# A change to a kernel

A Trainium2 kernel in raw Bass. Each change is traced through the code before it is run; then its result is given, and at the end why.

## The inputs

From the reference program:

~~~python
D_MODEL = 2048
BATCH = 1
SEQ = 256
DEPTH = 1
D_MIX = D_MODEL
HG_DK = 128
HG_DV = 128
HG_WIDTH = D_MIX // 2
HG_HEADS = HG_WIDTH // HG_DV
HG_QK = HG_HEADS * HG_DK
GDN_DK = 128
GDN_DV = 128
GDN_WIDTH = D_MIX - HG_WIDTH
GDN_HEADS = GDN_WIDTH // GDN_DV
GDN_QK = GDN_HEADS * GDN_DK
CONV_K = 4
CHUNK = 64
D_FF = 4 * D_MODEL
N_MOD = 6
EPS = 1e-6
HG_COLS = 2 * HG_QK + 2 * HG_WIDTH
GDN_CONV_CH = 2 * GDN_QK + GDN_WIDTH
GDN_COLS = GDN_CONV_CH + GDN_WIDTH + 2 * GDN_HEADS
IN_COLS = HG_COLS + GDN_COLS
D_CONV = D_MODEL // 2
CONV_WIDTH = 3
N_HEADS = 16
N_KV_HEADS = 4
HEAD_DIM = 64
D_ATTN = N_HEADS * HEAD_DIM
D_KV = N_KV_HEADS * HEAD_DIM
WINDOW = 128
BLOCK = 128
ROPE_THETA = 10000.0
N_BRANCH = 2
D_FF_2 = 5632
SPLIT_SIZES = (D_CONV, D_CONV, D_CONV, D_ATTN, D_KV, D_KV, D_MODEL, D_MODEL)
SPLIT_POINTS = tuple(int(p) for p in np.cumsum(SPLIT_SIZES)[:-1])
D_IN_PROJ = int(sum(SPLIT_SIZES))
_drawn_inputs = setup_inputs
def setup_inputs(seed=0):
    out = dict(first_inputs(seed))
    for name, value in second_inputs(seed + 1).items():
        if name != "x":
            out[name + "_2"] = value
    return out
def setup_inputs(seed=0):
    import zlib
    import numpy as np
    out = dict(_drawn_inputs(seed))
    spreads = {}
    factors = {'post_mix_norm': 2.689,
     'pre_ffn_norm': 2.752,
     'post_ffn_norm': 2.962,
     'hg_norm': 3.445,
     'gdn_norm': 4.327,
     'norm_mix_g_2': 3.163,
     'b_gate_2': 8.0,
     'sink_logits_2': 64.0,
     'norm_ffn_g_2': 15.54,
     'ffn_conv_b_2': 15.13,
     'norm_final_g_2': 7.946}
    for name, (base, spread) in spreads.items():
        noise = np.random.default_rng([zlib.crc32(name.encode()), seed]).standard_normal(out[name].shape)
        drawn = base * np.exp(spread * noise) if base else spread * noise
        out[name] = __import__('jax').numpy.asarray(drawn.astype(out[name].dtype))
    for name, factor in factors.items():
        out[name] = (out[name] * factor).astype(out[name].dtype)
    return out
~~~

## The kernel

This version passes the check below. Parts that the changes do not touch are left out, as marked.

~~~python
from contextlib import ExitStack
import numpy as np
import concourse.bass as bass
from concourse import mybir
F32 = mybir.dt.float32
F32R = mybir.dt.float32r
U32 = mybir.dt.uint32
ALU = mybir.AluOpType
ACT = mybir.ActivationFunctionType
AX = mybir.AxisListType
P = 128
SEQ = 256
NT = SEQ // P
D = 2048
KT = D // P
CH = 512
# ... lines 17 to 22 stand in the diff
UN = GH * NT
LEVELS = 7
EPS = 1e-6
LOWEST = -87.0
FF1 = 4 * D
FF2 = 5632
AH, AKV, AD = 16, 4, 64
# ... lines 30 to 69 left out
GEMM = {}
_g = 0
for _name, _n in SECTIONS:
    GEMM[_name] = _g
    _g += _n
STEPS = GEMM["ffn"]
# ... lines 76 to 82 stand in the diff
          (("gdn", 1, "v"), HG_COLS + 2048 + CH, 1), (("gdn", 1, "gate"), HG_COLS + 3072 + CH, 2),
# ... lines 84 to 86 left out
BUFFER = {_name: _b for _name, _c, _b in CHUNKS}
KEPT = {_x[0]: (_n % 2, _n // 2 + 1) for _n, _x in enumerate(CHUNKS)}
def ada_steps():
    early = [9, 9, 10, 11, 13, 14, 14, 15, 16, 19, 20, 20, 21, 22, 22, 23, 24, 24, 25, 26, 26]
    late = [29, 29, 30, 30, 31, 31, 32, 33, 34, 36, 36]
    second = FIRST + GDN_STAGES
# ... lines 93 to 99 stand in the diff
ADA_AT = {n: [k for k in range(len(ADA_STEP)) if ADA_STEP[k] == n] for n in range(STEPS)}
# ... lines 101 to 108 left out
SECOND = ([("in", _c, 8) for _name, _c in IN2] + [("za", 0, 8), ("zb", 0, 8), ("za", 1, 8), ("zb", 1, 8), ("oa", 0, 4), ("oo", 0, 4)]
          + [("za", 2, 8), ("zb", 2, 8), ("oa", 1, 4), ("oo", 1, 4), ("za", 3, 8), ("zb", 3, 8), ("oa", 2, 4), ("oo", 2, 4),
             ("oa", 3, 4), ("oo", 3, 4)] + [("mix", _n, 8) for _n in range(4)])
TWO_STEPS = sum(_n for _x, _c, _n in SECOND)
TWO_AT, TWO_END, CHUNK_AT = [], {}, {}
for _k, (_x, _c, _n) in enumerate(SECOND):
# ... lines 115 to 120 stand in the diff
TILE = {}
# ... lines 122 to 142 left out
USES = {}
_u = [0, 0, 0]
for _name, _n in [("win", (8, 8, 0)), ("out", (4, 4, 0)), ("ffn", (33, 32, 15)),
                  ("two", (15, 14, 0)), ("ffn2", (33, 22, 11))]:
    USES[_name] = list(_u)
    _u = [a + b for a, b in zip(_u, _n)]
def two_blocks(nc, ins, consts, out, probe=None):
    a = ins
    with ExitStack() as ctx:
        def sem(name):
            return ctx.enter_context(nc.semaphore(name))
# ... lines 154 to 156 left out
        def at(name, shape, kb, dt=F32):
            n = 4 * int(np.prod(shape))
            assert kb * KB + n <= 207 * KB, (name, kb, n)
            return nc.alloc_sbuf_tensor_at(name, [P] + list(shape), dt, offset=BASE + int(kb * KB))
# ... lines 161 to 164 left out
        op_a = [at("op_a_hi", [KT, SEQ], 48, F32R), at("op_a_lo", [KT, SEQ], 64, F32R)]
# ... lines 166 to 172 left out
        X = at("X", [NT, D], 125)
        acc = at("acc", [2, D], 141)
        ada_raw = at("ada_raw", [2, 2 * CH], 125)
        acc_w = at("acc_w", [D], 133)
        chunks = [at(f"chunk{n}", [NT, CH], 141 + 4 * n) for n in range(5)]
        ada_raw_f = at("ada_raw_f", [2, 2 * CH], 80)
        gate_rows_f = at("gate_rows_f", [2, D], 88)
        acc_f = at("acc_f", [D], 141)
        XN = at("XN", [NT, D], 157)
        H32 = at("H32", [2, 4, SEQ], 173)
# ... lines 183 to 188 stand in the diff
        Y = at("Y", [NT, D], 189)
# ... lines 190 to 199 left out
        proj2 = at("proj2", [NT, 9 * CH], 141)
        at_t = [at(f"at_t{n}", [UN, P], 177 + 4 * n) for n in range(7)]
        op_c = [at("op_c_hi", [KT, SEQ], 141, F32R), at("op_c_lo", [KT, SEQ], 157, F32R)]
        z_t = [[at(f"z{x}{n}", [NT, CH], 177 + 8 * n + 4 * k) for k, x in enumerate("ab")] for n in range(2)]
# ... lines 204 to 210 stand in the diff
        fin_norm = at("fin_norm", [D], 141)
# ... lines 212 to 215 left out
        def col(name):
            for r, tile in enumerate(ROW_TILES):
                k = 0
                for what, n in tile:
                    if what == name:
                        return cols[:, r, k:k + n]
                    k += n
            raise KeyError(name)
        used = [0]
        def tiny(n):
            used[0] += n
            assert used[0] <= 256
# ... lines 228 to 234 stand in the diff
        gsm = at("gsm", [256], 205)
# ... lines 236 to 247 left out
        def pair(n):
            return bank[:, 2 * n:2 * n + 2, :]
        def side(n):
            return (n + (n >= TILE[("op1", 0, "t0")]) + (n >= TILE[("op3", 0, "t0")])) % 2
        def half(n):
            return bank[:, 6:8, :] if side(n) == 0 else bank[:, 4:6, :]
        def flat(n):
            return half(n).rearrange("p b n -> p (b n)")
        loaded = sem("loaded")
        rows_zeroed = sem("rows_zeroed")
        x_landed = sem("x_landed")
# ... lines 259 to 267 stand in the diff
        w_used = sem("w_used")
        taken = [sem(f"pair{n}_taken") for n in range(3)]
# ... lines 270 to 280 left out
        norm_src = sem("norm_src")
        rms_raw = sem("rms_raw")
        xn_ready = sem("xn_ready")
# ... lines 284 to 289 stand in the diff
            "ge", "gate", "sq", "ss", "rs", "on", "o", "hi", "lo")}
# ... lines 291 to 295 left out
        ff = {n: sem("ff_" + n) for n in ("act", "made", "hi", "lo", "zero")}
        att = {n: sem("att_" + n) for n in ("cv", "conv", "m", "hi", "lo", "kr", "qr", "kt", "qt", "s", "mx", "p", "pt",
# ... lines 298 to 304 stand in the diff
                self.eng, self.s, self.n = eng, s, 0
            def link(self, ins):
                ins.then_inc(self.s, 1)
                self.n += 1
                self.eng.wait_ge(self.s, self.n)
            def mark(self, ins):
                ins.then_inc(self.s, 1)
                self.n += 1
# ... lines 313 to 319 stand in the diff
                pass
            else:
                act.wait_ge(w_used, g + gj - RAW + 1)
            nc.scalar.activation(w_hi[:, gj % RAW], raw[:, j % RAW], ACT.Copy).then_inc(hi_ready, 1)
        def split_lo(dve, g, gj, j):
            dve.wait_ge(hi_ready, g + gj + 1)
            nc.vector.tensor_tensor(w_lo[:, gj % RAW], raw[:, j % RAW], w_hi[:, gj % RAW].bitcast(F32),
                                    ALU.subtract).then_inc(lo_ready, 1)
# ... lines 328 to 345 left out
        def chunk(pe, g, gj, op, kts, where, kt0=0):
# ... lines 347 to 361 left out
        KP = KT // PK
# ... lines 363 to 370 left out
        def two_uses(k):
            return USES["two"][k % 2] + k // 2
# ... lines 373 to 375 left out
        o_out = out[0].rearrange("(t p) d -> p t d", p=P)
# ... lines 377 to 392 left out
        ADA_BASE = 4 * KT
# ... lines 394 to 404 left out
        def _(sp):
# ... lines 406 to 434 left out
            for n in range(STEPS):
# ... lines 436 to 443 left out
                if n == HG_FIRST + GROUPS * HG_STAGES + 2:
                    sp.wait_ge(hg["lo"], GROUPS)
                    sp.dma_start(gate_rows[:, 0], bcast(a["b_ada"][0, 2 * D:3 * D], D)).then_inc(late, 16)
                    sp.dma_start(gate_rows[:, 1], bcast(a["post_mix_norm"][0], D)).then_inc(late, 16)
# ... lines 448 to 454 stand in the diff
            for k in range(a0, a0 + 2):
# ... lines 456 to 501 left out
            sp.dma_start(fin_norm[:], bcast(a["norm_final_g_2"], D)).then_inc(late, 16)
# ... lines 503 to 512 stand in the diff
            def tile_free(n):
                if reader[side(n)] is not None:
                    pe.wait_ge(*reader[side(n)])
# ... lines 516 to 518 left out
            def units(n, fn, s, value, count=UN):
                tile_free(n)
                for u in range(count):
                    mm = fn(u, flat(n)[:, u * P:(u + 1) * P])
                tile_done(mm, n, s, value)
            def turned(o, src):
                return nc.tensor.transpose(o, src, ident)
# ... lines 526 to 541 left out
            pe.wait_ge(ada_used, 2 * KT)
# ... lines 543 to 559 stand in the diff
            QE, KE = [QE0, QE1], [KE0, KE1]
# ... lines 561 to 723 left out
            def gate_sums(name, q, src, ada, done):
                pe.wait_ge(ada_used, ada)
                for h in range(2):
                    n = TILE[(name, 0, q + str(h))]
                    tile_free(n)
                    for b in range(2):
                        mm = mul(half(n)[:, b], ones[:], src[:, (2 * h + b) * CH:(2 * h + b + 1) * CH])
                    tile_done(mm, n, gt_ready, done + h)
# ... lines 732 to 745 left out
            for n in range(STEPS):
# ... lines 747 to 753 left out
                else:
# ... lines 755 to 757 left out
                    if k == 0 and c % 4 == 0:
                        s = gd if c < 4 else hg
                        pe.wait_ge(s["hi"], GROUPS)
                        pe.wait_ge(s["lo"], GROUPS)
# ... lines 762 to 768 stand in the diff
# ... lines 769 to 774 left out
            def up_turning(g, where, turn):
                for j in range(KP):
# ... lines 777 to 785 stand in the diff
                        between()
                    pe.wait_ge(taken[x], u_ff[x] + 2 * i + c // 2 + (x == 0))
                    chunk(pe, g, gj + 2 * c, of(hid), 4, pair(x))
# ... lines 789 to 796 left out
            down(0, g0 + 8, KP, lambda: turn_hidden(1))
# ... lines 798 to 805 stand in the diff
# ... lines 806 to 870 left out
            for n in range(TWO_STEPS):
# ... lines 872 to 880 left out
                elif x == "mix":
                    op = of(op_c)
                    if c == 0:
                        pe.wait_ge(gate["lo"], j // 2 + 1)
                else:
                    op = of(op_a)
# ... lines 887 to 896 stand in the diff
# ... lines 897 to 939 left out
        def _(act):
            st = Steps(act, act_step)
            def take(n):
                act.wait_ge(made, n + 1)
            def f(dst, src, func, s=None, **kw):
                ins = nc.scalar.activation(dst, src, func, **kw)
                return ins if s is None else ins.then_inc(s, 1)
# ... lines 947 to 959 left out
            def rms(src, junk, *waits):
                for w in waits:
                    act.wait_ge(*w)
                for t in range(NT):
                    st.link(f(junk[:], src[:, t], ACT.Square, accum_out=sq_sum[:, t:t + 1]))
                st.link(f(r_a, sq_sum, ACT.Ln, scale=1.0 / D, bias=eps))
                f(rstd, r_a, ACT.Exp, rms_raw, scale=-0.5)
            def round_rows(k, g):
# ... lines 968 to 975 stand in the diff
            f(ab_hi[:], ab_raw[:], ACT.Copy, gd["ab_hi"])
# ... lines 977 to 1148 left out
            def keep(c):
# ... lines 1150 to 1152 left out
                f(chunks[CHUNKS[c][2]][:], pair(c % 2), ACT.Copy, taken[c % 2])
# ... lines 1154 to 1171 stand in the diff
                    split_hi(act, s, k, g, k)
                    if k in hooks:
                        hooks[k]()
# ... lines 1175 to 1182 left out
            def round_hidden(i, g):
                act.wait_ge(ff["made"], i + 1)
# ... lines 1185 to 1191 stand in the diff
                if first:
                    hooks[2] = lambda: relu_up(0, g0)
                hi_pieces(s0 - 8 + 16 * i, g, 16, hooks)
# ... lines 1195 to 1205 stand in the diff
                yield
# ... lines 1207 to 1242 left out
            def stages():
# ... lines 1244 to 1248 left out
                yield from conv_stages()
# ... lines 1250 to 1256 stand in the diff
                act.wait_ge(taken[k % 2], two_uses(k) + 1)
                f(z[:], z[:], ACT.Sigmoid, gate["e"])
# ... lines 1259 to 1269 stand in the diff
                    keep_in(k)
                k = TWO_END.get(n - 2)
                if k is not None and SECOND[k][0] in ("za", "zb"):
                    gate_sigmoid(k)
# ... lines 1274 to 1289 stand in the diff
                    act.wait_ge(f2["lo"], i)
                f(sga[:], cva[:], ACT.Silu, f2["e"])
            def round_hidden2(i, g, op=hid2):
                act.wait_ge(f2["h"], i + 1)
# ... lines 1294 to 1300 stand in the diff
                         19: lambda: take_up(i, 1, g + 16), 20: lambda: silu_up(i)}
# ... lines 1302 to 1309 left out
                ffn2_turn(i)
# ... lines 1311 to 1317 stand in the diff
            st = Steps(dve, dve_step)
            def take(n):
                dve.wait_ge(made, n + 1)
# ... lines 1321 to 1324 left out
            def tt(out_, x, y, op, s=None):
                ins = v.tensor_tensor(out_, x, y, op)
                return ins if s is None else ins.then_inc(s, 1)
# ... lines 1328 to 1346 left out
            def add_ada(kt, src, dst, first=False):
                if first:
                    v.tensor_scalar(dst, src, kt, None, ALU.mult).then_inc(ada_used, 1)
                else:
# ... lines 1351 to 1376 stand in the diff
                    n = TILE[(name, 0, f"t{q}")]
                    take(n)
                    if q >= 2:
                        dve.wait_ge(op_lo, 4 * k + q - 1)
# ... lines 1381 to 1396 stand in the diff
                kt, q = n % KT, n // KT
# ... lines 1398 to 1653 left out
            def gate_row(name, q, dst, rows_, landed_late):
                dve.wait_ge(late, landed_late)
                for h in range(2):
                    n = TILE[(name, 0, q + str(h))]
                    take(n)
                    part = slice(1024 * h, 1024 * (h + 1))
# ... lines 1660 to 1665 stand in the diff
# ... lines 1666 to 1669 left out
                for g in range(GROUPS):
# ... lines 1671 to 1677 stand in the diff
                dve.wait_ge(taken[c % 2], USES["out"][c % 2] + c // 2)
# ... lines 1679 to 1709 stand in the diff
                tt(dst[:, :, CH * c:CH * (c + 1)], dst[:, :, CH * c:CH * (c + 1)], pair(x), ALU.add, taken[x])
            def low_hidden(i):
                dve.wait_ge(ff["hi"], i + 1)
                tt(hid[1][:].rearrange("p k n -> p (k n)"), flat(0), hid[0][:].rearrange("p k n -> p (k n)").bitcast(F32),
                   ALU.subtract, ff["lo"])
            s0, g0 = GEMM["ffn"], GEMM["ffn"]
            lows(g0, KP, {}, 2)
# ... lines 1717 to 1723 stand in the diff
# ... lines 1724 to 1738 left out
# ... lines 1739 to 1751 stand in the diff
                k = CHUNK_AT[("in", c)]
                dve.wait_ge(taken[k % 2], two_uses(k) + 1)
# ... lines 1754 to 1856 left out
                    tt(part[1], tile(M), part[0].bitcast(F32), ALU.subtract, att["lo"])
# ... lines 1858 to 1865 left out
            def gate_in(k, x, n):
                y = int(x == "zb")
# ... lines 1868 to 1875 stand in the diff
                            .index(("zb" if y else "za", n)))
                dve.wait_ge(gate["made"], n)
# ... lines 1878 to 1898 left out
# ... lines 1899 to 1912 stand in the diff
# ... lines 1913 to 1921 left out
                for j in range(4):
                    ins = v.scalar_tensor_tensor(out=dst[:, j, 1:], in0=src[:, j, :SEQ - 1], scalar=at_(taps_f[0], j),
# ... lines 1924 to 1926 left out
                for j in range(4):
                    ins = v.scalar_tensor_tensor(out=dst[:, j, :SEQ - 1], in0=src[:, j, 1:], scalar=at_(taps_f[2], j),
# ... lines 1929 to 1938 left out
            def ffn2_turn(i, first=False):
# ... lines 1940 to 1948 left out
                else:
# ... lines 1950 to 1969 stand in the diff
# ... lines 1970 to 2018 left out
    arrays, ins = {}, {}
# ... lines 2020 to 2022 left out
        ins[name] = nc.dram_tensor(f"in_{name}", x.shape, mybir.dt.from_np(x.dtype), kind="ExternalInput").ap()
# ... lines 2024 to 2029 left out
~~~

## The check

Each version is built for the chip and then run in the instruction-level simulator with its race detector on. The run must end, and the outputs must be finite and agree with the reference within bounds. A version can fail by a data race, a semaphore race, a deadlock, NaN or inf, wrong values, a read of memory that it has not written, or a refusal by the build. The simulator fills memory that was never written with NaN and refuses most reads of bytes that still belong to an earlier tile.

## Change 1, to the kernel above

~~~diff
--- before.py
+++ after.py
@@ -17,6 +17,7 @@
 PK = 2
 RAW = 4
 EARLY = 8
+EARLY_USES = 4
 HEADS = 8
 GH = 4
 GROUPS = HEADS // GH
@@ -76,7 +77,7 @@
 FIRST = 27
 GDN_STAGES, HG_STAGES = 37, 19
 HG_FIRST = FIRST + GROUPS * GDN_STAGES
-GT_STEP = STEPS - 2
+GT_STEP = STEPS - 11
 CHUNKS = [(("gdn", 0, "q"), HG_COLS, 0), (("gdn", 0, "k"), HG_COLS + 1024, 1), (("gdn", 0, "v"), HG_COLS + 2048, 2),
           (("gdn", 0, "gate"), HG_COLS + 3072, 3),
           (("gdn", 1, "q"), HG_COLS + CH, 4), (("gdn", 1, "k"), HG_COLS + 1024 + CH, 0),
@@ -93,7 +94,7 @@
     shift = [2 * n + 2 for n in range(11)] + [FIRST + k for k in early]
     scale = [FIRST + k for k in late] + [second + k for k in early]
     gate = ([second + k for k in late] + [HG_FIRST + HG_STAGES * g + k for g in range(GROUPS) for k in (0, 0, 11, 14, 15, 16, 18)]
-            + [HG_FIRST + GROUPS * HG_STAGES + k for k in (1, 3, 5, 8, 11, 13, 15)])
+            + [HG_FIRST + GROUPS * HG_STAGES + k for k in (0, 1, 3, 4, 6, 7, 8)])
     assert len(shift) == len(scale) == len(gate) == 2 * KT
     return shift + scale + gate
 ADA_STEP = ada_steps()
@@ -115,6 +116,7 @@
     TWO_AT += [(_k, _j) for _j in range(_n)]
     TWO_END[len(TWO_AT) - 1] = _k
     CHUNK_AT[(_x, _c)] = _k
+SECOND_LAST = len(SECOND) - 1
 ATT_STEP = 25
 CONV_STEP = 74
 TURN_STEP = {_n + 4: SECOND[_k][1] for _n, _k in TWO_END.items() if SECOND[_k][0] == "oo"}
@@ -183,6 +185,9 @@
         X_T = at("X_T", [KT, SEQ], 173)
         junk = at("junk", [D], 64)
         junk_y = at("junk_y", [D], 149)
+        junk_2 = at("junk_2", [CH], 177)
+        junk_3 = at("junk_3", [CH], 185)
+        XO = at("XO", [NT, D], 189)
         Y1 = at("Y1", [NT, D], 48)
         X0 = at("X0", [NT, D], 64)
         gate_rows = at("gate_rows", [2, D], 173)
@@ -204,7 +209,7 @@
         ma = at("ma", [2, NT, CH], 197)
         gbias = [at(f"gbias{n}", [2, CH], 193 - 20 * n) for n in range(2)]
         hid2 = [at("hid2_hi", [4, SEQ], 157, F32R), at("hid2_lo", [4, SEQ], 161, F32R)]
-        hid2_end = [at("hid2_end_hi", [4, SEQ], 185, F32R), at("hid2_end_lo", [4, SEQ], 189, F32R)]
+        hid2_end = [at("hid2_end_hi", [4, SEQ], 149, F32R), at("hid2_end_lo", [4, SEQ], 153, F32R)]
         up_a, up_g = at("up_a", [NT, CH], 165), at("up_g", [NT, CH], 169)
         cva, cvg = at("cva", [4, SEQ], 173), at("cvg", [4, SEQ], 177)
         sga = at("sga", [4, SEQ], 181)
@@ -228,7 +233,8 @@
             return small[:, used[0] - n:used[0]]
         c_act, scale_m, shift_m, scale_f, shift_f = (tiny(KT) for _ in range(5))
         lb, one_lb, tmp16 = tiny(HEADS), tiny(HEADS), tiny(KT)
-        sq_sum, rstd, r_a, r_ms, r_b, r_n = (tiny(NT) for _ in range(6))
+        sq_sum, rstd, r_a, r_ms, r_b, r_n, r_two, r_three = (tiny(NT) for _ in range(8))
+        parts = tiny(4 * NT).rearrange("p (t c) -> p t c", t=NT)
         eps = tiny(1)
         hsum, hrstd = tiny(UN), tiny(UN)
         k_mx, k_nm, k_sum, k_es, k_rd = (tiny(8) for _ in range(5))
@@ -259,9 +265,9 @@
         late = sem("late")
         ab_landed = sem("ab_landed")
         landed = [sem(f"landed{n}") for n in range(RAW)]
-        early_landed = [sem(f"early_landed{n}") for n in range(EARLY)]
+        ada_landed = [sem(f"ada_landed{n}") for n in range(2)]
+        early_landed = landed[:2] + ada_landed + [sem(f"early_landed{n}") for n in range(4, EARLY)]
         xt_ready = sem("xt_ready")
-        ada_landed = [sem(f"ada_landed{n}") for n in range(2)]
         ada_used = sem("ada_used")
         hi_ready = sem("hi_ready")
         lo_ready = sem("lo_ready")
@@ -284,6 +290,9 @@
         h32_ready = sem("h32_ready")
         op_hi = sem("op_hi")
         op_lo = sem("op_lo")
+        sq_part = sem("sq_part")
+        sq_ready = sem("sq_ready")
+        r_ready = sem("r_ready")
         stored = sem("stored")
         hg = {n: sem("hg_" + n) for n in (
             "zero", "q", "e", "f", "lf", "d", "exp", "qe", "ke", "pred", "kd", "kde", "qde", "kh", "qd", "kht", "s1",
@@ -298,7 +307,7 @@
                                             "es", "pv")}
         gate = {n: sem("gate_" + n) for n in ("e", "m", "made", "hi", "lo")}
         f2 = {n: sem("f2_" + n) for n in ("made", "cva", "cvg", "e", "h", "hi", "lo", "sum")}
-        fin = {n: sem("fin_" + n) for n in ("out",)}
+        fin = {n: sem("fin_" + n) for n in ("out", "rest")}
         block = ctx.enter_context(nc.Block())
         class Steps:
             def __init__(self, eng, s):
@@ -313,7 +322,7 @@
             def wait(self):
                 self.eng.wait_ge(self.s, self.n)
         def raw_landed(eng, s, j):
-            eng.wait_ge(landed[j % RAW], 4 * (s + j - j % RAW) + 16)
+            eng.wait_ge(landed[j % RAW], (16 * EARLY_USES if j % RAW < 2 else 0) + 4 * (s + j - j % RAW) + 16)
         def split_hi(act, s, j, g, gj):
             raw_landed(act, s, j)
             if isinstance(g, int) and g + gj < RAW:
@@ -448,7 +457,7 @@
             s, g = GEMM["ffn"], GEMM["ffn"]
             for k in range(KP):
                 load_w("ffn", s, g, k, w_piece(w_ff1, PK * k, 0))
-            sp.wait_ge(norm_src, 1)
+            sp.wait_ge(norm_src, NT)
             sp.dma_start(gate_rows_f[:, 0], bcast(a["b_ada"][0, 5 * D:6 * D], D)).then_inc(late, 16)
             sp.dma_start(gate_rows_f[:, 1], bcast(a["post_ffn_norm"][0], D)).then_inc(late, 16)
             a0 = 3 * 2 * KT
@@ -503,10 +512,12 @@
             for c in range(4):
                 for k in range(2):
                     load_w("ffn2", s + 256, g + 256, 2 * c + k, w_piece(w_dn, FF2 // P - 4 + PK * k, CH * c))
-            for t in range(NT):
-                sp.wait_ge(fin["out"], t + 1)
-                sp.dma_start(o_out[:, t], XN[:, t]).then_inc(stored, 16)
-            sp.wait_ge(stored, 16 * NT)
+            for h in range(2):
+                for t, s in ((0, fin["out"]), (1, fin["rest"])):
+                    part = slice(D // 2 * h, D // 2 * (h + 1))
+                    sp.wait_ge(s, h + 1)
+                    sp.dma_start(o_out[:, t, part], XO[:, t, part]).then_inc(stored, 16)
+            sp.wait_ge(stored, 16 * 2 * NT)
         @block.tensor
         def _(pe):
             reader = [None, None]
@@ -543,17 +554,22 @@
             column_sums(TILE[("mod", 0, "sh")], acc[:, 0], 1)
             pe.wait_ge(ada_used, 4 * KT)
             column_sums(TILE[("mod", 0, "sc")], acc[:, 1], 2)
-            def turn_rows(name, k):
-                pe.wait_ge(xn_ready, 2 * k + 2)
-                for q in range(4):
-                    n = TILE[(name, 0, f"t{q}")]
-                    units(n, lambda u, o: turned(o, XN[:, u % NT, (4 * q + u // NT) * P:(4 * q + u // NT + 1) * P]),
-                          h32_ready, 4 * k + q + 1)
+            def turn_normed(q):
+                pe.wait_ge(xn_ready, 3 + q)
+                n = TILE[("op1", 0, f"t{q}")]
+                units(n, lambda u, o: turned(o, XN[:, u % NT, (4 * q + u // NT) * P:(4 * q + u // NT + 1) * P]),
+                      h32_ready, 4 + q + 1)
+            def turn_rows(k, q):
+                n = TILE[(f"op{k}", 0, f"t{q}")]
+                units(n, lambda u, o: turned(o, X[:, u % NT, (4 * q + u // NT) * P:(4 * q + u // NT + 1) * P]),
+                      op_lo, 4 * k + q + 1)
             def first_chunk(g, where, k):
-                if k != 2:
-                    assert side(TILE[(f"op{k}", 0, "t2")]) == 1
-                    pe.wait_ge(h32_ready, 4 * k + 3)
+                assert side(TILE[(f"op{k}", 0, "t2")]) == 1
+                pe.wait_ge(*((h32_ready, 7) if k == 1 else (op_lo, 15)))
                 for j in range(KP):
+                    if k == 3 and j == 2:
+                        pe.wait_ge(taken[SECOND_LAST % 2], two_uses(SECOND_LAST) + 1)
+                        turn_rows(3, 3)
                     pe.wait_ge(op_lo, 4 * k + j // 2 + 1)
                     piece(pe, g, j, *of(op_a), PK * j, where, j == 0, j == KP - 1)
             Q, K, B, D0, D1, QE0, QE1, KE0, KE1, A = hg_t
@@ -762,7 +778,8 @@
                     piece(pe, 0, n, *of_b(8 if c < 4 else 0), PK * k, pair(c % 2), k == 0, k == 3)
                 next(stage, None)
             next(stage, None)
-            turn_rows("op1", 1)
+            for q in range(4):
+                turn_normed(q)
             u_ff = USES["ffn"]
             def turn_block(src, s):
                 for kt in range(4):
@@ -777,9 +794,11 @@
                     piece(pe, g, j, *of(op_a), PK * j, where, j == 0, j == KP - 1)
                     if j == 3:
                         turn()
-            def down(i, g, gj, between=None):
+            def down(i, g, gj, between=None, begin=None):
                 pe.wait_ge(ff["hi"], i + 1)
                 pe.wait_ge(ff["lo"], i + 1)
+                if begin:
+                    begin()
                 for c in range(4):
                     x = (c + 1) % 2
                     if c == 2 and between:
@@ -798,8 +817,10 @@
             with pe.Fori(2, FF1 // CH) as i:
                 up(i, g0 - 8 + 16 * i)
                 down(i - 1, g0 - 8 + 16 * i, KP, lambda: turn_hidden(i))
-            down(FF1 // CH - 1, g0 + 248, 0, lambda: gate_sums("gt2", "f", acc_f, ADA_BASE + 8 * KT, 3))
-            turn_rows("op2", 2)
+            down(FF1 // CH - 1, g0 + 248, 0, begin=lambda: gate_sums("gt2", "f", acc_f, ADA_BASE + 8 * KT, 3))
+            for q in range(2):
+                pe.wait_ge(norm_src, NT + q + 1)
+                turn_rows(2, q)
             S, KR, PT, QTs, KTs = at_t[0:2], at_t[2], at_t[2:4], at_t[4:6], at_t[6]
             def attention_stages():
                 yield
@@ -887,10 +908,16 @@
                     if k == 0:
                         pe.wait_ge(op_lo, 8 + j // 2 + 1)
                 piece(pe, GEMM["two"], n, *op, PK * j, pair(k % 2), j == 0, j == pieces - 1)
+                if n in (1, 3):
+                    pe.wait_ge(norm_src, NT + 3 + n // 2)
+                    turn_rows(2, 2 + n // 2)
+                if TWO_END.get(n - 2, 0) and SECOND[TWO_END[n - 2]][0] == "mix":
+                    c = SECOND[TWO_END[n - 2]][1]
+                    pe.wait_ge(taken[TWO_END[n - 2] % 2], two_uses(TWO_END[n - 2]) + 1)
+                    turn_rows(3, c)
                 if n in TURN_STEP:
                     turn_mixed(TURN_STEP[n])
                 next(stage, None)
-            turn_rows("op3", 3)
             u_f2 = USES["ffn2"]
             def up2(i, g, turn=None):
                 pe.wait_ge(taken[2], u_f2[2] + i)
@@ -968,8 +995,27 @@
                 for q in range(4):
                     act.wait_ge(h32_ready, 4 * k + q + 1)
                     f(op_a[0][:, 4 * q:4 * q + 4], X_T[:, 4 * q:4 * q + 4] if k == 0 else H32[:, q % 2], ACT.Copy, op_hi)
-                    if k or q < 3:
+                    if k == 0 and q < 3:
                         split_hi(act, g, q, g, q)
+            squared = [0]
+            def squares(src, c, into):
+                part = slice(CH * c, CH * (c + 1))
+                if squared[0]:
+                    act.wait_ge(sq_part, squared[0])
+                st.link(f(into[:, 0:CH], src[:, 0, part], ACT.Square, accum_out=parts[:, 0, c:c + 1]))
+                f(into[:, 0:CH], src[:, 1, part], ACT.Square, sq_part, accum_out=parts[:, 1, c:c + 1])
+                squared[0] += 1
+            def root(n):
+                act.wait_ge(sq_ready, n)
+                st.link(f(r_a, sq_sum, ACT.Ln, scale=1.0 / D, bias=eps))
+                f(rstd, r_a, ACT.Exp, rms_raw, scale=-0.5)
+            def scaled_hi(k, q, gain):
+                n = TILE[(f"op{k}", 0, f"t{q}")]
+                take(n)
+                for kt in range(4):
+                    x = 4 * q + kt
+                    ins = f(op_a[0][:, x], flat(n)[:, kt * SEQ:(kt + 1) * SEQ], ACT.Copy, scale=gain[:, x:x + 1])
+                ins.then_inc(op_hi, 1)
             act.wait_ge(ones_set, 1)
             rms(X, junk, (x_landed, 16))
             act.wait_ge(ab_landed, 16)
@@ -1154,18 +1200,28 @@
             def keep_out(c):
                 act.wait_ge(w_used, GEMM["out"] + 4 * (c + 1))
                 f(Y1[:, :, CH * c:CH * (c + 1)], pair(c % 2), ACT.Copy, taken[c % 2])
+            def squares_out(c):
+                act.wait_ge(hg["lo"], GROUPS)
+                act.wait_ge(taken[c % 2], USES["out"][c % 2] + 3 + c // 2)
+                squares(Y1, c, junk_y)
             stage = stages()
             for n in range(STEPS):
-                if n + 3 < STEPS:
-                    split_hi(act, 0, n + 3, 0, n + 3)
+                split_hi(act, 0, n + 3, 0, n + 3)
                 if n % KP == 1 and KP < n <= GEMM["out"] + KP:
                     keep(n // KP - 1)
                 if n >= GEMM["out"] and (n - GEMM["out"] - 5) % 4 == 0 and 0 <= (n - GEMM["out"] - 5) // 4 < 4:
                     keep_out((n - GEMM["out"] - 5) // 4)
                 next(stage, None)
+                if n in (STEPS - 10, STEPS - 6, STEPS - 2):
+                    squares_out((n - STEPS + 10) // 4)
             u = USES["ffn"]
-            rms(Y1, junk_y, (taken[0], u[0]), (taken[1], u[1]))
-            rms(X, junk, (norm_src, 1))
+            squares_out(3)
+            root(1)
+            for t in range(NT):
+                act.wait_ge(norm_src, t + 1)
+                st.link(f(junk_y[:], X[:, t], ACT.Square, accum_out=sq_sum[:, t:t + 1]))
+            st.link(f(r_a, sq_sum, ACT.Ln, scale=1.0 / D, bias=eps))
+            f(rstd, r_a, ACT.Exp, rms_raw, scale=-0.5)
             round_rows(1, GEMM["ffn"])
             def hi_pieces(s, g, n, hooks, first=0):
                 for k in range(first, n):
@@ -1185,7 +1241,7 @@
                 act.wait_ge(w_used, g)
                 f(hid[0][:].rearrange("p k n -> p (k n)"), flat(0), ACT.Copy, ff["hi"])
             s0, g0 = GEMM["ffn"], GEMM["ffn"]
-            hi_pieces(s0, g0, KP, {}, RAW)
+            hi_pieces(s0, g0, KP, {}, RAW - 1)
             def ffn_turn(i, first=False):
                 g = g0 - 8 + 16 * i
                 hooks = {5: lambda: round_hidden(i - 1, g), 11: lambda: relu_up(i, g)}
@@ -1195,11 +1251,20 @@
             ffn_turn(1, True)
             with act.Fori(2, FF1 // CH) as i:
                 ffn_turn(i)
-            hi_pieces(s0 + 248, g0 + 248, 8, {2: lambda: round_hidden(FF1 // CH - 1, g0 + 248)})
             u = USES["two"]
-            rms(Y, junk, (taken[0], u[0]), (taken[1], u[1]))
-            rms(X, junk, (norm_src, 2))
-            round_rows(2, GEMM["two"])
+            def squares_down(c):
+                act.wait_ge(taken[(c + 1) % 2], u[(c + 1) % 2] - 1 + c // 2)
+                squares(Y, c, junk_y)
+            hi_pieces(s0 + 248, g0 + 248, 11, {2: lambda: round_hidden(FF1 // CH - 1, g0 + 248),
+                                               8: lambda: squares_down(0), 10: lambda: squares_down(1)})
+            squares_down(2)
+            squares_down(3)
+            root(2)
+            for q in range(4):
+                scaled_hi(2, q, col("mix2"))
+                squares(X, q, junk_y)
+            split_hi(act, GEMM["two"], RAW - 1, GEMM["two"], RAW - 1)
+            root(3)
             S, PT, QTs, KTs = at_t[0:2], at_t[2:4], at_t[4:6], at_t[6]
             def attention_stages():
                 yield
@@ -1250,7 +1315,10 @@
             def keep_in(k):
                 c = SECOND[k][1]
                 act.wait_ge(taken[k % 2], two_uses(k))
-                f(proj2[:, :, CH * c:CH * (c + 1)], pair(k % 2), ACT.Copy, taken[k % 2])
+                act.wait_ge(r_ready, 1)
+                for t in range(NT):
+                    ins = f(proj2[:, t, CH * c:CH * (c + 1)], pair(k % 2)[:, t], ACT.Copy, scale=r_two[:, t:t + 1])
+                ins.then_inc(taken[k % 2], 1)
             def gate_sigmoid(k):
                 x, n = SECOND[k][:2]
                 z = z_t[n % 2][x == "zb"]
@@ -1259,11 +1327,20 @@
             def round_mixed(n):
                 act.wait_ge(gate["made"], n + 1)
                 f(op_c[0][:, 4 * n:4 * n + 4].rearrange("p k n -> p (k n)"), flat(0), ACT.Copy, gate["hi"])
+            def squares_mix(k):
+                act.wait_ge(taken[k % 2], two_uses(k) + 1)
+                squares(X, SECOND[k][1], junk_2)
             stage = stages()
             g = GEMM["two"]
             for n in range(TWO_STEPS):
-                if n >= 1 and n + 3 < TWO_STEPS:
+                if n >= 1:
                     split_hi(act, g, n + 3, g, n + 3)
+                k = TWO_END.get(n - 2)
+                if k is not None and SECOND[k][0] == "mix":
+                    squares_mix(k)
+                k = TWO_END.get(n - 3)
+                if k is not None and SECOND[k][0] == "mix":
+                    scaled_hi(3, SECOND[k][1], col("ffn2"))
                 k = TWO_END.get(n - 1)
                 if k is not None and SECOND[k][0] == "in":
                     act.wait_ge(w_used, g + n)
@@ -1274,16 +1351,20 @@
                 if n in TURN_STEP:
                     round_mixed(TURN_STEP[n])
                 next(stage, None)
-            u = USES["ffn2"]
+            squares_mix(SECOND_LAST)
+            scaled_hi(3, 3, col("ffn2"))
             exp_ln_tables()
-            rms(X, junk, (taken[0], u[0]), (taken[1], u[1]))
-            round_rows(3, GEMM["ffn2"])
+            root(4)
             s0, g0 = GEMM["ffn2"], GEMM["ffn2"]
             def take_up(i, k, g):
                 act.wait_ge(w_used, g)
                 if not (isinstance(i, int) and i == 0):
                     act.wait_ge(f2["made"], 2 * i - 1 + k)
-                f((up_a, up_g)[k][:], pair((2, 0)[k]), ACT.Copy, taken[(2, 0)[k]])
+                if isinstance(i, int) and i == 0 and k == 0:
+                    act.wait_ge(r_ready, 2)
+                for t in range(NT):
+                    ins = f((up_a, up_g)[k][:, t], pair((2, 0)[k])[:, t], ACT.Copy, scale=r_three[:, t:t + 1])
+                ins.then_inc(taken[(2, 0)[k]], 1)
             def silu_up(i):
                 act.wait_ge(f2["cva"], i + 1)
                 if not (isinstance(i, int) and i == 0):
@@ -1294,7 +1375,7 @@
                 if g is not None:
                     act.wait_ge(w_used, g)
                 f(op[0][:], sga[:], ACT.Copy, f2["hi"])
-            hi_pieces(s0, g0, 16, {11: lambda: take_up(0, 0, g0 + 8)}, RAW)
+            hi_pieces(s0, g0, 16, {11: lambda: take_up(0, 0, g0 + 8)}, RAW - 1)
             def ffn2_turn(i, first=False):
                 g = g0 - 8 + 24 * i
                 hooks = {5: lambda: round_hidden2(i - 1, g), 11: lambda: take_up(i, 0, g + 8),
@@ -1311,7 +1392,14 @@
             n = FF2 // CH - 1
             hi_pieces(s0 + 256, g0 + 256, 8, {1: lambda: round_hidden2(n, None, hid2_end)})
             exp_ln_tables()
-            rms(X, junk, (taken[0], _u[0]), (taken[1], _u[1]))
+            for c in range(4):
+                act.wait_ge(taken[(c + 1) % 2], _u[(c + 1) % 2] - 1 + c // 2)
+                squares(X, c, junk_3)
+            root(5)
+            act.wait_ge(r_ready, 3)
+            for h in range(2):
+                part = XO[:, 1, D // 2 * h:D // 2 * (h + 1)]
+                f(part, part, ACT.Copy, fin["rest"], scale=r_n[:, 1:2])
         @block.vector
         def _(dve):
             v = nc.vector
@@ -1351,26 +1439,49 @@
                     v.scalar_tensor_tensor(out=dst, in0=src, scalar=kt, in1=dst, op0=ALU.mult, op1=ALU.add).then_inc(ada_used, 1)
             def add_woven_ada(k):
                 kt, h = k % (2 * KT) // 2, k % 2
-                dve.wait_ge(ada_landed[h], 16 * (k // 2) + 16)
+                dve.wait_ge(ada_landed[h], 16 * EARLY_USES + 16 * (k // 2) + 16)
                 if kt:
                     dve.wait_ge(ada_used, ADA_BASE + k - 1)
                 add_ada(c_act[:, kt:kt + 1], ada_raw[:, h], acc_w[:, 2 * CH * h:2 * CH * (h + 1)], kt == 0)
-            def newton(k):
+            def newton(k, r=None, done=None):
+                if not k:
+                    dve.wait_ge(rms_raw, 1)
+                st.link(v.tensor_scalar(r_ms, sq_sum, 1.0 / D, EPS, ALU.mult, ALU.add))
                 dve.wait_ge(rms_raw, k + 1)
-                st.link(v.tensor_scalar(r_ms, sq_sum, 1.0 / D, EPS, ALU.mult, ALU.add))
                 st.link(tt(r_b, rstd, rstd, ALU.mult))
                 st.link(tt(r_b, r_b, r_ms, ALU.mult))
                 st.link(v.tensor_scalar(r_b, r_b, -0.5, 1.5, ALU.mult, ALU.add))
-                st.link(tt(r_n, rstd, r_b, ALU.mult))
+                if done:
+                    tt(r, rstd, r_b, ALU.mult, r_ready)
+                    dve.wait_ge(r_ready, done)
+                else:
+                    st.link(tt(r_n, rstd, r_b, ALU.mult))
+            def gather(n):
+                dve.wait_ge(sq_part, 4 * n)
+                v.tensor_reduce(sq_sum, parts, AX.X, ALU.add).then_inc(sq_ready, 1)
+                dve.wait_ge(sq_ready, n)
             def scaled_rows():
                 for t in range(NT):
                     v.tensor_scalar(XN[:, t], X[:, t], r_n[:, t:t + 1], None, ALU.mult).then_inc(xn_ready, 1)
+            def scaled_lo(k, q, gain):
+                n = TILE[(f"op{k}", 0, f"t{q}")]
+                dve.wait_ge(op_hi, 4 * k + q + 1)
+                for kt in range(4):
+                    x = 4 * q + kt
+                    ins = v.scalar_tensor_tensor(out=op_a[1][:, x], in0=flat(n)[:, kt * SEQ:(kt + 1) * SEQ], scalar=gain[:, x:x + 1],
+                                                 in1=op_a[0][:, x].bitcast(F32), op0=ALU.mult, op1=ALU.subtract)
+                ins.then_inc(op_lo, 1)
             def low_rows(k, q, src):
                 dve.wait_ge(op_hi, 4 * k + q + 1)
                 tt(op_a[1][:, 4 * q:4 * q + 4], src, op_a[0][:, 4 * q:4 * q + 4].bitcast(F32), ALU.subtract, op_lo)
-            def operand(name, k, r, scale, shift, g):
+            def operand(name, k, r, scale, shift):
+                dve.wait_ge(rms_raw, r + 1)
                 newton(r)
-                scaled_rows()
+                for q in range(4):
+                    for t in range(NT):
+                        part = slice(CH * q, CH * (q + 1))
+                        ins = v.tensor_scalar(XN[:, t, part], X[:, t, part], r_n[:, t:t + 1], None, ALU.mult)
+                    ins.then_inc(xn_ready, 1)
                 def low(q):
                     low_rows(k, q, H32[:, q % 2])
                 for q in range(4):
@@ -1381,16 +1492,11 @@
                     for kt in range(4):
                         x = 4 * q + kt
                         src = flat(n)[:, kt * SEQ:(kt + 1) * SEQ]
-                        if shift is None:
-                            ins = v.tensor_scalar(H32[:, q % 2, kt], src, scale[:, x:x + 1], None, ALU.mult)
-                        else:
-                            ins = v.tensor_scalar(H32[:, q % 2, kt], src, scale[:, x:x + 1], shift[:, x:x + 1],
-                                                  ALU.mult, ALU.add)
+                        ins = v.tensor_scalar(H32[:, q % 2, kt], src, scale[:, x:x + 1], shift[:, x:x + 1],
+                                              ALU.mult, ALU.add)
                     ins.then_inc(h32_ready, 1)
                     if q:
                         low(q - 1)
-                    if q >= 2:
-                        split_lo(dve, g, q - 2, q - 2)
                 low(3)
             dve.wait_ge(acc_zeroed, 1)
             for n in range(2 * KT):
@@ -1660,6 +1766,10 @@
                     tt(dst[:, part], flat(n), rows_[:, 0, part], ALU.add, gt_ready)
                     dve.wait_ge(gt_ready, (1 if q == "m" else 3) + h)
                     st.link(tt(dst[:, part], dst[:, part], rows_[:, 1, part], ALU.mult))
+                    yield
+            def times_gate(src, c, gate_):
+                d = src[:, :, CH * c:CH * (c + 1)]
+                st.mark(tt(d, d, gate_[:, CH * c:CH * (c + 1)].unsqueeze(1).to_broadcast([P, NT, CH]), ALU.mult))
             def stages():
                 yield
                 yield from decay_stages()
@@ -1671,7 +1781,7 @@
                     yield from hg_stages(g)
                 for _ in range(GT_STEP - HG_FIRST - GROUPS * HG_STAGES):
                     yield
-                gate_row("gt", "m", acc_w, gate_rows, 32)
+                yield from gate_row("gt", "m", acc_w, gate_rows, 32)
             def add_out(c):
                 dve.wait_ge(w_used, GEMM["out"] + 4 * (c + 1))
                 d = Y1[:, :, CH * (c % 4):CH * (c % 4 + 1)]
@@ -1679,31 +1789,31 @@
                 tt(d, d, pair(c % 2), ALU.add, taken[c % 2])
             stage = stages()
             for n in range(STEPS):
-                if n + 2 < STEPS:
-                    split_lo(dve, 0, n + 2, n + 2)
+                split_lo(dve, 0, n + 2, n + 2)
                 for k in ADA_AT[n]:
                     add_woven_ada(k)
                 c = n - GEMM["out"] - 5
                 if c >= 16 and c % 4 == 0:
                     add_out(c // 4)
                 next(stage, None)
-            next(stage, None)
+                if n in (STEPS - 9, STEPS - 5, STEPS - 1):
+                    c = (n - STEPS + 9) // 4
+                    dve.wait_ge(sq_part, c + 1)
+                    times_gate(Y1, c, acc_w)
             add_out(7)
+            gather(1)
+            times_gate(Y1, 3, acc_w)
+            newton(1)
+            dve.wait_ge(x_landed, 32)
+            for t in range(NT):
+                v.scalar_tensor_tensor(out=X[:, t], in0=Y1[:, t], scalar=r_n[:, t:t + 1], in1=X0[:, t],
+                                       op0=ALU.mult, op1=ALU.add).then_inc(norm_src, 1)
+            operand("op1", 1, 2, scale_f, shift_f)
             def lows(g, n, hooks, first=0):
                 for k in range(first, n):
                     split_lo(dve, g, k, k)
                     if k in hooks:
                         hooks[k]()
-            def residual(r, y, gate, x, x_from):
-                newton(r)
-                for t in range(NT):
-                    st.link(v.scalar_tensor_tensor(out=y[:, t], in0=y[:, t], scalar=r_n[:, t:t + 1], in1=gate[:],
-                                                   op0=ALU.mult, op1=ALU.mult))
-                st.link(tt(x[:], x_from[:], y[:], ALU.add))
-                v.tensor_copy(r_b, r_n).then_inc(norm_src, 1)
-            dve.wait_ge(x_landed, 32)
-            residual(1, Y1, acc_w, X, X0)
-            operand("op1", 1, 2, scale_f, shift_f, GEMM["ffn"])
             def add_down(dst, i, c, g):
                 x = (c + 1) % 2
                 dve.wait_ge(w_used, g)
@@ -1717,7 +1827,7 @@
             dve.wait_ge(ff["zero"], 1)
             def add_ffn_ada(kt, h, first=False):
                 a0 = 6 * KT
-                dve.wait_ge(ada_landed[h], 16 * (a0 // 2 + kt) + 16)
+                dve.wait_ge(ada_landed[h], 16 * EARLY_USES + 16 * (a0 // 2 + kt) + 16)
                 if not first:
                     dve.wait_ge(ada_used, ADA_BASE + a0 + 2 * kt + h - 1)
                 add_ada(c_act[:, kt:kt + 1] if isinstance(kt, int) else c_act[:, bass.ds(kt, 1)], ada_raw_f[:, h],
@@ -1739,13 +1849,35 @@
             with dve.Fori(2, FF1 // CH) as i:
                 ffn_turn(i)
             i, g = FF1 // CH - 1, g0 + 248
-            lows(g, 8, {1: lambda: add_down(Y, i, 2, g - 2), 2: lambda: (add_down(Y, i, 3, g), low_hidden(i)),
-                        5: lambda: add_down(Y, i, 0, g + 2),
-                        7: lambda: (add_down(Y, i, 1, g + 4), gate_row("gt2", "f", acc_f, gate_rows_f, 64))})
+            gt2 = gate_row("gt2", "f", acc_f, gate_rows_f, 64)
+            def times_down(c):
+                dve.wait_ge(sq_part, 4 + c + 1)
+                times_gate(Y, c, acc_f)
+            lows(g, 10, {1: lambda: add_down(Y, i, 2, g - 2), 2: lambda: (add_down(Y, i, 3, g), low_hidden(i)),
+                         3: lambda: next(gt2), 4: lambda: next(gt2),
+                         5: lambda: add_down(Y, i, 0, g + 2), 7: lambda: add_down(Y, i, 1, g + 4)})
+            times_down(0)
             add_down(Y, i, 2, g + 6)
+            times_down(1)
             add_down(Y, i, 3, g + 8)
-            residual(3, Y, acc_f, X, X)
-            operand("op2", 2, 4, col("mix2"), None, GEMM["two"])
+            times_down(2)
+            gather(2)
+            times_down(3)
+            newton(3)
+            def residual_quarter(q):
+                part = slice(CH * q, CH * (q + 1))
+                for t in range(NT):
+                    ins = v.scalar_tensor_tensor(out=X[:, t, part], in0=Y[:, t, part], scalar=r_n[:, t:t + 1], in1=X[:, t, part],
+                                                 op0=ALU.mult, op1=ALU.add)
+                ins.then_inc(norm_src, 1)
+            residual_quarter(0)
+            residual_quarter(1)
+            for q in range(4):
+                scaled_lo(2, q, col("mix2"))
+                if q < 2:
+                    residual_quarter(2 + q)
+            gather(3)
+            newton(4, r_two, 1)
             C, M = at_t[5], at_t[6]
             S, KR, TMP = at_t[0:2], at_t[2], at_t[3]
             def kept(c):
@@ -1868,8 +2000,10 @@
                 dve.wait_ge(late, 64 + 32 * (n + 1))
                 if n >= 2:
                     dve.wait_ge(gate["m"], n - 1)
-                b = gbias[n % 2][:, y].unsqueeze(1)
-                tt(z_t[n % 2][y][:], pair(k % 2), b.to_broadcast([P, NT, CH]), ALU.add, taken[k % 2])
+                for t in range(NT):
+                    ins = v.scalar_tensor_tensor(out=z_t[n % 2][y][:, t], in0=pair(k % 2)[:, t], scalar=r_two[:, t:t + 1],
+                                                 in1=gbias[n % 2][:, y], op0=ALU.mult, op1=ALU.add)
+                ins.then_inc(taken[k % 2], 1)
             def branch(k, x, n):
                 y = int(x == "oo")
                 dve.wait_ge(gate["e"], 1 + [SECOND[j][:2] for j in range(len(SECOND)) if SECOND[j][0] in ("za", "zb")]
@@ -1899,14 +2033,18 @@
             stage = stages()
             g = GEMM["two"]
             for n in range(TWO_STEPS):
-                if n + 2 < TWO_STEPS:
-                    split_lo(dve, g, n + 2, n + 2)
+                split_lo(dve, g, n + 2, n + 2)
                 chunk_done(n - 1)
+                k = TWO_END.get(n - 4)
+                if k is not None and SECOND[k][0] == "mix":
+                    scaled_lo(3, SECOND[k][1], col("ffn2"))
                 if n in TURN_STEP:
                     low_mixed(TURN_STEP[n])
                 next(stage, None)
             chunk_done(TWO_STEPS - 1)
-            operand("op3", 3, 5, col("ffn2"), None, GEMM["ffn2"])
+            scaled_lo(3, 3, col("ffn2"))
+            gather(4)
+            newton(5, r_three, 2)
             g0 = GEMM["ffn2"]
             taps_f, bias_f = [cols[:, 2 + k, 0:88] for k in range(3)], col("ffn_bias")
             def conv_up(i, k, dst, s):
@@ -1950,20 +2088,28 @@
                     hooks[1] = lambda: add_down(X, i, 2, g - 2)
                     hooks[3] = lambda: add_down(X, i, 3, g)
                 lows(g, 24, hooks)
+            def times_final(c):
+                part = slice(CH * c, CH * (c + 1))
+                st.mark(tt(XO[:, :, part], X[:, :, part], fin_norm[:, part].unsqueeze(1).to_broadcast([P, NT, CH]), ALU.mult))
             ffn2_turn(1, True)
             with dve.Fori(2, FF2 // CH) as i:
                 ffn2_turn(i)
             i, g = FF2 // CH - 1, g0 + 256
             lows(g, 8, {0: lambda: product_up(i), 1: lambda: (low_hidden2(i, hid2_end), add_down(X, i, 2, g - 2)),
                         2: lambda: add_down(X, i, 3, g),
-                        5: lambda: add_down(X, i, 0, g + 2), 7: lambda: add_down(X, i, 1, g + 4)})
+                        5: lambda: add_down(X, i, 0, g + 2), 6: lambda: (dve.wait_ge(late, 16 * 13), times_final(0)),
+                        7: lambda: add_down(X, i, 1, g + 4)})
+            times_final(1)
             add_down(X, i, 2, g + 6)
+            times_final(2)
             add_down(X, i, 3, g + 8)
-            newton(6)
-            dve.wait_ge(late, 16 * 13)
-            for t in range(NT):
-                v.scalar_tensor_tensor(out=XN[:, t], in0=X[:, t], scalar=r_n[:, t:t + 1], in1=fin_norm[:],
-                                       op0=ALU.mult, op1=ALU.mult).then_inc(fin["out"], 1)
+            gather(5)
+            times_final(3)
+            newton(6, r_n, 3)
+            st.wait()
+            for h in range(2):
+                part = XO[:, 0, D // 2 * h:D // 2 * (h + 1)]
+                v.tensor_scalar(part, part, r_n[:, 0:1], None, ALU.mult).then_inc(fin["out"], 1)
         @block.gpsimd
         def _(pool):
             p = nc.gpsimd
~~~

### Trace

1. Hunks in order.
- Constants: EARLY_USES=4. GT_STEP moves from STEPS-2 to STEPS-11, the last seven ada steps move earlier, and SECOND_LAST is added.
- Buffers: junk_2 at 177, junk_3 at 185, XO at 189, hid2_end at 149/153, plus tiny r_two, r_three and parts.
- Semaphores: early_landed reuses landed[0:2] and ada_landed. New ones are sq_part, sq_ready, r_ready and fin["rest"]. raw_landed and the ada waits gain 16*EARLY_USES.
- sync: waits norm_src NT and stores XO by halves.
- tensor: turn_normed and turn_rows(k, q). op2 quarters 0,1 come before the "two" loop and 2,3 inside it at n=1,3. op3 quarters follow the mix chunks, and gate_sums for gt2 moves to begin.
- scalar: squares, root, scaled_hi; the splits of next-section pieces are moved; r_two/r_three scale the evacuations.
- vector: gather, scaled_lo, times_gate, residual_quarter; split_lo bounds are removed; operand remains only for op1.

2. Step numbers. HG_FIRST = 27+74 = 101, and the groups end at 139. "out" has 8 chunks of 4 pieces and "win" 16 of 8, so STEPS = 160 and GT_STEP = 149. The last ada add is at 139+8 = 147, before 149. gate_row yields after each half, so its halves fall at 149 and 150 if the hidden stages fill as before. `times_gate(Y1, 0, acc_w)` comes at 151, after both.

3. Does the squares handshake at the end of "out" close? DVE runs add_out(4) at n=149. ACT at 150 waits taken[0] >= 8+3; chunk 4 is the third use of pair 0, so the count matches. DVE at 151 waits sq_part 1. Chunks 5 and 6 follow at 153/154/155 and 157/158/159. The last is add_out(7), then squares_out(3), then gather(1) waiting for 4. `act.wait_ge(sq_part, squared[0])` orders the junk rewrites.

4. Are sq_sum, r_a and rstd overwritten too early? root(1) waits sq_ready 1. The ACT sums over X wait norm_src, which follows newton(1). rms_raw reaches 1 to 7 for newton(0) to newton(6), and r_ready 1, 2, 3 match their `done` values. Each gather on DVE follows a wait on rms_raw for the prior Ln, so no rewrite passes a reader.

5. Memory around op1: junk_y is 149 to 157 KiB when full and XN starts at 157. X0 (64) is still read by DVE for t=1 while ACT squares X[:,0]; the junk there is junk_y, not junk at 64. X[:,1] covers acc_w (133 to 141), whose last reader times_gate is a `mark` that newton's next link waits out. No overlap is left unordered here.

6. Weight handoff out of "out". ACT splits up to n+3 = 162, ffn pieces 0,1,2; hi_pieces starts at RAW-1 = 3. DVE splits up to 161, pieces 0,1; lows starts at 2. All op1 turns are issued before first_chunk, so piece 0 is not in front of any of them. That handoff is contiguous.

7. Shared landing semaphores: landed[0:2] first count 4 early uses (32 ada loads over 8 buffers), 64 in all, and raw_landed adds 64. Could a weight load fill an early wait's count? The Trainium skill, on DMA, warns that two transfers in flight on one semaphore can do that. The issue order in sync is left out, so this stays undecided.

8. Handoff into "two", engine by engine. FF1 has 16 chunks of 16 pieces, so g0+256 = GEMM["two"].
- ACT: `hi_pieces(s0 + 248, g0 + 248, 11, ...)` gives the last 8 ffn pieces and "two" pieces 0,1,2. Then for q in 0..3: scaled_hi(2,q) and squares. Only then `split_hi(act, GEMM["two"], RAW - 1, ...)`, piece 3.
- DVE: `lows(g, 10, ...)` gives "two" pieces 0 and 1. Then the residual quarters and scaled_lo(2,0..3), gather(3), newton(4). Piece 2 is split at loop n=0 by `split_lo(dve, g, n + 2, n + 2)`, after all of those.
- PE: turn_rows(2,0) and (2,1), then the loop. At n it issues `piece(pe, GEMM["two"], n, ...)` first, and after it `if n in (1, 3)` issues turn_rows(2, 2 + n // 2).

9. Run by hand. PE turns q=0 at norm_src 3 and q=1 at 4. ACT and DVE raise op_hi and op_lo to 9 and 10. PE n=0 needs op_lo 9 and weight piece 0, both present. n=1 is the same with piece 1, then it waits norm_src 5 (residual_quarter(2), issued after scaled_lo(2,0)) and turns q=2. ACT scaled_hi(2,2) and DVE scaled_lo(2,2) follow; op_lo is 11.

10. PE n=2: op_lo 10 is met, but the piece needs w_lo of piece 2. Is it made? DVE now stands in scaled_lo(2,3) at `dve.wait_ge(op_hi, 4 * k + q + 1)`, value 12. op_hi 12 comes from ACT scaled_hi(2,3), which does take(TILE[("op2", 0, "t3")]). That tile is made by PE's turn_rows(2,3), issued after pieces 2 and 3. So PE waits for DVE's split of piece 2, DVE for ACT, and ACT for PE.

11. Could the cycle be open? The body of piece is left out, but a product with w_lo[:, 2] cannot precede split_lo of piece 2, and lo_ready is raised only there. The previous order had all op2 turns before piece 0, so DVE's operand could finish first. No other printed place splits piece 2 on DVE or turns q=3. ACT has the same knot one piece later: piece 3's hi half stands behind scaled_hi(2,3), while turn q=3 stands behind piece 3.

12. Remaining places. op3: PE waits op_lo 15 before first_chunk and turns q=3 before piece 2. Before scaled_lo(3,3), the unbounded DVE loop gives pieces 0,1, which PE j=0,1 use; there the turn comes at j==2 ahead of the piece, so it closes. Scaled operands are legal: one PSUM input, `[P,1]` scales, fp32-width outputs. fin halves wait s at 1 and 2 and the DVE/ACT writers each raise two.

13. Weighing. The three-engine cycle at "two" piece 2 lies on every schedule, since each queue is in program order. The shared landing counts are only possible trouble. The forecast is a hang before any second-block projection finishes.

Verdict before the run: it deadlocks (chance of passing: 5 in 100).

### Result

The version deadlocked.

~~~text
DeadlockException: Deadlock detected!
simulate(): machine quiescent with 27 timeline(s) still parked — deadlock:
  core 0 I-11437: parked on SemWait { wait: SyncWait { sync_type: semaphore, id: 123, ant_name: Some("made"), wait_mode: sem_ge_imm, wait_value: Some(122), wait_reg: None }, receive_overhead_ns: 8 }
  core 0 I-14295: parked on SemWait { wait: SyncWait { sync_type: semaphore, id: 138, ant_name: Some("op_hi"), wait_mode: sem_ge_imm, wait_value: Some(12), wait_reg: None }, receive_overhead_ns: 7 }
[cut]
~~~

## Trying a fix

Steps 8 to 11 found it. The vector queue is parked in `scaled_lo(2, 3)` on `op_hi` 12, the scalar queue on `made` 122, the q=3 turn. The tensor queue's line is cut. A repair must issue both turns before piece 2, leaving the split order alone.

~~~diff
--- before.py
+++ after.py
@@ -909,7 +909,7 @@
                         pe.wait_ge(op_lo, 8 + j // 2 + 1)
                 piece(pe, GEMM["two"], n, *op, PK * j, pair(k % 2), j == 0, j == pieces - 1)
-                if n in (1, 3):
-                    pe.wait_ge(norm_src, NT + 3 + n // 2)
-                    turn_rows(2, 2 + n // 2)
+                if n in (0, 1):
+                    pe.wait_ge(norm_src, NT + 3 + n)
+                    turn_rows(2, 2 + n)
                 if TWO_END.get(n - 2, 0) and SECOND[TWO_END[n - 2]][0] == "mix":
                     c = SECOND[TWO_END[n - 2]][1]
~~~

Pieces 0 and 1 are split before the operand work. Turn q=2 then needs `norm_src` 5 and likely `op_lo` 9, turn q=3 needs 6 and likely 10; neither needs piece 2. Both scaled halves finish, `gather(3)`, `root(3)` and `newton(4)` follow, and piece 2 is split. Tile order stays. The op3 handoff already turns before piece 2. The main risk is a hidden race or left-out wait in the second block, which has not yet run. Chance of passing: 70 in 100.

The patched version failed with a data race.

~~~text
RaceCondition: Single-core race (core 0)
READ(X_64) without proper synchronization with prior op WRITE(X_64) which is DVE instruction #2080, but this READ is only synchronized with DVE instructions through #2076.
Prior Instruction I-15602 : DVE TensorTensor wait:S[w_used]>=874 out=[dt.float32@X_64_set:[[4096, 128], [2048, 2], [1, 512]]] in=[dt.float32@X_64_set:[[4096, 128], [2048, 2], [1, 512]], dt.float32@bank_set+1024:[[4096, 128], [1, 1024]]] op=AluOpType.add  update:S[pair1_taken]++1
Current Instruction I-15606 : DVE TensorTensor wait:S[late]>=208 out=[dt.float32@XO_83_set:[[4096, 128], [2048, 2], [1, 512]]] in=[dt.float32@X_64_set:[[4096, 128], [2048, 2], [1, 512]], dt.float32@fin_norm_146_set:[[2048, 128], [0, 2], [1, 512]]] op=AluOpType.mult  update:S[dve_step]++1
~~~

### A second try, on top of the first

The deadlock is gone; a race it hid now shows. The message names an add into `X` that raises `pair1_taken` and a multiply reading `X` into `XO`, ordered only through DVE instruction #2076, not #2080. For c=0 `add_down` takes x = (c + 1) % 2 = 1 and raises only `taken[1]`. The added hook 6 waits `late` 16 * 13 = 208, then `times_final(0)` reads that quarter. Queue order does not complete the write, and `split_lo`'s waits do not count it. `times_down` is covered by `sq_part`; `times_final` has no such wait. Quarters 1 and 2 share the slip; `gather(5)` covers quarter 3. The repair is a wait on the add's own count, `_u[x] - 1 + c // 2`, as the scalar queue uses. Placed in `times_final`, it serves all four without tying the vector queue to another engine.

~~~diff
--- before.py
+++ after.py
@@ -2091,4 +2091,5 @@
             def times_final(c):
                 part = slice(CH * c, CH * (c + 1))
+                dve.wait_ge(taken[(c + 1) % 2], _u[(c + 1) % 2] - 1 + c // 2)
                 st.mark(tt(XO[:, :, part], X[:, :, part], fin_norm[:, part].unsqueeze(1).to_broadcast([P, NT, CH]), ALU.mult))
             ffn2_turn(1, True)
~~~

Each wait names an increment already issued earlier on the vector queue: one below the pair's total for quarters 0 and 1, the total for 2 and 3. So it cannot deadlock if the totals are right, and the scalar queue already relies on them. The `XO` products are marked and waited out before the last scaling. What remains open is a left-out buffer overlapping `XO` or `junk_3`, and the final values, which have not yet been compared. Chance of passing: 84 in 100.

The patched version passed the check.

The run confirms both repairs in the simulator: the handoff into `two` closes and the `X` reads are ordered; the patched version was not run on a chip. Turn q=2 now precedes piece 1, and turn q=3 precedes piece 2. The first cause's "must issue both turns before piece 2" is too strong: q=2 already did, and splitting pieces 2 and 3, both halves, before the waits for turn q=3 would also break the cycle. For quarter 3 the new wait only repeats `gather(5)`.

## Why change 1 failed

The deciding rule comes from the code: each wait holds everything behind it on its engine. Before the change, `turn_rows("op2", 2)` issued all four turns ahead of the `two` loop, so no piece stood in front of a turn. The Trainium skill's PSUM page makes the scalar and vector queues strict FIFO and keeps matmuls in program order, so a chip would hang too (not run).

The second fault has its own rule: queue order does not complete a write before a later read on the same engine. The Trainium skill's VectorE page says that the pipeline drain does not make such a read safe. Before the change, the final scaling of `X` followed `newton(6)`, whose wait on `rms_raw` stood behind the scalar engine's waits on both `taken` totals. `times_final` reads each quarter ahead of that.

The trace in hindsight. The trace's forecast was right. Steps 8 to 10 decided it: pieces 0 and 1 low and 0 to 2 high are ready, and tensor pieces 2 and 3 stand before the last turn.

The trace passes over one place. `times_final(0)`, `times_final(1)` and `times_final(2)` read `X` after `add_down` on the same engine, with no wait on `taken`. The deadlock stopped the first run before that code. The first try's forecast allowed for a hidden race, but its patch left this one in, and its run failed there.

Step 11 rested on the unprinted body of `piece`. The first try supports it: moving the two turns alone let the run go on to the final scaling. Step 2 leaned on hidden stages filling, and step 7 stayed open because the sync issue order is left out. The patched version leaves those lines alone and passes, which settles them for the simulator only. Step 11's remark about high piece 3 also holds in the code: its split still stands behind `scaled_hi(2, 3)`, and the cure is that turn q=3 no longer stands behind piece 3.

To carry over. When turns or other producers are woven between matmul pieces, list for each engine the order of piece splits and turn handling, and check that no split needed before a turn is queued behind the wait for that turn. When a read is moved up close to its write on the same engine, check that a wait still orders the read after that write, by its own count or through another engine's.
